# A change to a kernel

A Trainium2 kernel in raw Bass. Each change is traced through the code before it is run; then its result is given, and at the end why.

## The inputs

From the reference program:

~~~python
D_MODEL = 1024
BATCH = 1
SEQ = 256
DEPTH = 1
DEC_BATCH = 1
DEC_SEQ = 1024
PAST_LEN = 128
A_HEADS = 8
A_HEAD_DIM = 64
A_WIDTH = A_HEADS * A_HEAD_DIM
A_CONV = 5
A_CHUNK = 64
B_GROUPS = ((128, 1), (512, 4), (2048, 16))
B_HEADS_PER_GROUP = 4
B_HEADS = B_HEADS_PER_GROUP * len(B_GROUPS)
B_HEAD_DIM = 64
B_WIDTH = B_HEADS * B_HEAD_DIM
B_OUT_WIDTH = B_HEADS_PER_GROUP * B_HEAD_DIM
B_BLOCK = 64
N_EXPERTS = 16
D_EXPERT = 1024
CAPACITY_FACTOR = 2
EPS = 1e-6
NEG = -1e30
SPLIT_POINTS = (3 * A_WIDTH,
                4 * A_WIDTH,
                4 * A_WIDTH + 2 * A_HEADS,
                4 * A_WIDTH + 4 * A_HEADS,
                4 * A_WIDTH + 4 * A_HEADS + 3 * B_WIDTH)
IN_WIDTH = 4 * A_WIDTH + 4 * A_HEADS + 3 * B_WIDTH + 2 * D_MODEL
kernel_name = "hybrid_deltanet_dilated_attn_ec_moe_encoder"
_drawn_inputs = setup_inputs
def setup_inputs(seed: int = 0) -> dict:
    key = jax.random.key(seed)
    ks = jax.random.split(key, 20)
    f32 = jnp.float32
    nrm = lambda k, shape, scale: jax.random.normal(k, shape, f32) * scale
    dt0 = jnp.exp(jax.random.uniform(ks[6], (DEPTH, 2, A_HEADS), f32, math.log(1e-3), math.log(1e-1)))
    return {
        "x_prompt": nrm(ks[0], (BATCH, SEQ, D_MODEL), 1.0),
        "x_sample": nrm(ks[1], (DEC_BATCH, DEC_SEQ, D_MODEL), 1.0),
        "norm_mix": 1.0 + nrm(ks[2], (DEPTH, D_MODEL), 0.02),
        "w_in": nrm(ks[3], (DEPTH, D_MODEL, IN_WIDTH), D_MODEL ** -0.5),
        "conv_w": nrm(ks[4], (DEPTH, A_CONV, 3 * A_WIDTH), A_CONV ** -0.5),
        "a_log": jnp.log(jax.random.uniform(ks[5], (DEPTH, 2, A_HEADS), f32, 1.0, 16.0)),
        "dt_bias": dt0 + jnp.log(-jnp.expm1(-dt0)),
        "a_norm": 1.0 + nrm(ks[7], (DEPTH, A_HEAD_DIM), 0.02),
        "w_proj_a": nrm(ks[8], (DEPTH, A_WIDTH, D_MODEL), A_WIDTH ** -0.5),
        "w_proj_b": nrm(ks[9], (DEPTH, B_OUT_WIDTH, D_MODEL), B_OUT_WIDTH ** -0.5),
        "w_out": nrm(ks[10], (DEPTH, D_MODEL, D_MODEL), D_MODEL ** -0.5),
        "norm_ffn": 1.0 + nrm(ks[11], (DEPTH, D_MODEL), 0.02),
        "w_router": nrm(ks[12], (DEPTH, D_MODEL, N_EXPERTS), D_MODEL ** -0.5),
        "w_gate": nrm(ks[13], (DEPTH, N_EXPERTS, D_MODEL, D_EXPERT), D_MODEL ** -0.5),
        "w_up": nrm(ks[14], (DEPTH, N_EXPERTS, D_MODEL, D_EXPERT), D_MODEL ** -0.5),
        "w_down": nrm(ks[15], (DEPTH, N_EXPERTS, D_EXPERT, D_MODEL), D_EXPERT ** -0.5),
        "norm_final": 1.0 + nrm(ks[16], (D_MODEL,), 0.02),
    }
def setup_inputs(seed=0):
    import zlib
    import numpy as np
    out = dict(_drawn_inputs(seed))
    spreads = {}
    factors = {'norm_mix': 2.969, 'a_norm': 4.656, 'norm_ffn': 3.375, 'norm_final': 2.861}
    for name, (base, spread) in spreads.items():
        noise = np.random.default_rng([zlib.crc32(name.encode()), seed]).standard_normal(out[name].shape)
        drawn = base * np.exp(spread * noise) if base else spread * noise
        out[name] = __import__('jax').numpy.asarray(drawn.astype(out[name].dtype))
    for name, factor in factors.items():
        out[name] = (out[name] * factor).astype(out[name].dtype)
    return out
~~~

## The kernel

This version passes the check below. Parts that the changes do not touch are left out, as marked.

~~~python
from contextlib import ExitStack, contextmanager
from dataclasses import dataclass
import numpy as np
import concourse.bass as bass
from concourse import mybir
ALU = mybir.AluOpType
ACT = mybir.ActivationFunctionType
F32 = mybir.dt.float32
U32 = mybir.dt.uint32
AX = mybir.AxisListType
P = 128
D = 1024
KT = D // P
TS, TP = 1024, 256
T = TS + TP
NT = T // P
# ... lines 17 to 26 left out
    held = []
# ... lines 28 to 51 left out
        mm = pe.matmul(out, stationary[a], moving[b], start=(first and n == 0), stop=(last and n == len(pairs) - 1))
# ... lines 53 to 62 left out
    sb = lambda n, d: ctx.enter_context(nc.sbuf_tensor(n, [P, 2, KT, P], d))
    sem = nc.alloc_semaphore
# ... lines 65 to 67 left out
        sb = lambda n, s, d=F32: ctx.enter_context(nc.sbuf_tensor(n, s, d))
        ps = lambda n, s: ctx.enter_context(nc.psum_tensor(n, s, F32))
        sem = ctx.enter_context(signals(nc))
# ... lines 71 to 182 left out
        sb = lambda n, s, d=F32: ctx.enter_context(nc.sbuf_tensor(n, s, d))
        ps = lambda n, s: ctx.enter_context(nc.psum_tensor(n, s, F32))
        sem = ctx.enter_context(signals(nc))
# ... lines 186 to 197 left out
        eps = sb("ch_eps", [P, 1])
# ... lines 199 to 442 left out
    low = n if ORDER[n] >= TS // P else n + 1
# ... lines 444 to 448 left out
def keep_busy(pe, bank, ident, count):
    for _ in range(count):
        pe.matmul(bank, ident[:], ident[:], start=True, stop=True)
def phase_attention(nc, io, dr, ident, spare, begun):
    with ExitStack() as ctx:
        sb = lambda n, s, d=F32: ctx.enter_context(nc.sbuf_tensor(n, s, d))
        ps = lambda n, s: ctx.enter_context(nc.psum_tensor(n, s, F32))
        sem = ctx.enter_context(signals(nc))
# ... lines 457 to 460 left out
        bias = sb("at_bias", [P, BIASES, GH, WIN])
# ... lines 462 to 627 left out
                def exponentials(u):
                    t, g = u // 3, u % 3
                    b = t % LOADED_AHEAD
                    act.wait_ge(max_done, u + 1)
                    if u >= 2:
                        act.wait_ge(exp_done, u - 1)
                    act.activation(negmax[:, u % 2, :], stage[:, b, g, GH * HD:GH * HD + GH], ACT.Copy, scale=-1.0).then_inc(neg_done, 1)
                    act.wait_ge(neg_done, u + 1)
                    if u >= 3:
                        act.wait_ge(turned_done, u - 2)
                    for slot, h in enumerate(UNIT_HEADS):
                        e = act.activation(p[:, u % 3, slot, :], s[:, u % 2, slot, :], ACT.Exp, bias=negmax[:, u % 2, h:h + 1],
                                           accum_out=stage[:, b, g, GH * HD + GH + h:GH * HD + GH + h + 1])
                    e.then_inc(exp_done, 1)
# ... lines 642 to 712 left out
def phase_tokens(nc, io, dr, nT, nT_lo, ident, wbuf, w_ready):
    with ExitStack() as ctx:
        sb = lambda n, s, d=F32: ctx.enter_context(nc.sbuf_tensor(n, s, d))
        ps = lambda n, s: ctx.enter_context(nc.psum_tensor(n, s, F32))
        sem = ctx.enter_context(signals(nc))
# ... lines 718 to 722 left out
        bias = sb("dc_bias", [P, 2, HEADS])
# ... lines 724 to 733 left out
        rows = sb("sc_rows", [P, 2, 2 * NH, CH])
        cols = sb("sc_cols", [P, 2, 5, NH])
# ... lines 736 to 1105 left out
        for d, k, rows in parts:
# ... lines 1107 to 1129 left out
        for form, src in ((0, xt), (1, x)):
# ... lines 1131 to 1138 left out
RING = 4
# ... lines 1140 to 1147 left out
LOADED_EARLY = 2
LOADS = 7
LT, AT, QT, KD = range(4)
DELTA_SHAPES = dict(la=[P, 4, NH, CH], blk=[P, 2, NH, BLK], kv=[P, 2, NH, HD], cols=[P, 5, NH])
# ... lines 1152 to 1157 left out
        half = slice(HD * d, HD * d + HD)
# ... lines 1159 to 1171 left out
        for dst, name in zip(self.masks, ("mask16", "mask32", "spread", "eye64")):
# ... lines 1173 to 1179 left out
    sb = lambda n, shape: ctx.enter_context(nc.sbuf_tensor(n, shape, F32))
# ... lines 1181 to 1183 left out
def phase_delta(nc, io, dr, ident, begun, load_ahead):
    with ExitStack() as ctx:
        sb = lambda n, s, d=F32: ctx.enter_context(nc.sbuf_tensor(n, s, d))
        ps = lambda n, s: ctx.enter_context(nc.psum_tensor(n, s, F32))
        sem = ctx.enter_context(signals(nc))
# ... lines 1189 to 1191 left out
        cols = [*begun.cols, *(sb(f"dl_cols{r}", DELTA_SHAPES["cols"]) for r in range(LOADED_EARLY, RING))]
# ... lines 1193 to 1437 left out
EXPERTS = 16
CAP_S, CAP_P = 2 * TS // EXPERTS, 2 * TP // EXPERTS
SLOTS = CAP_S + CAP_P
HALF = 512
MIXER_WEIGHTS = 4
def shared_weights(nc, ctx, io):
    held = ctx.enter_context(nc.sbuf_tensor("weights", [P, HELD, KT, PIECE], F32))
    wide = [held[:, n:n + 2].rearrange("p s k c -> p (s k c)").rearrange("p (k c) -> p k c", c=D) for n in range(0, HELD, 2)]
    mixer = wide[0], wide[1][:, 0:2], wide[2:]
    mixer_ready = nc.alloc_semaphore("mixer_weights_ready")
    w_loaded = [nc.alloc_semaphore(f"expert_weights_{n}_loaded") for n in range(HELD)]
    def load_mixer(engine):
        rows = lambda w: w.rearrange("(k p) c -> p k c", p=P)
# ... lines 1451 to 1465 stand in the diff
        sem = ctx.enter_context(signals(nc))
        wa, wb, wo = weights
# ... lines 1468 to 1470 left out
        eps = sb("mg_eps", [P, 1])
# ... lines 1472 to 1478 left out
        st = sb("mg_st", [P, 2, 128])
# ... lines 1480 to 1484 left out
        mix_t = sb("mg_mix_t", [P, KT, P])
        x2 = sb("mg_x2", [P, 2, D])
        sqx = sb("mg_sqx", [P, D])
# ... lines 1488 to 1517 stand in the diff
            @block.sync
            def _(sp):
# ... lines 1520 to 1535 left out
                for c in range(NT + LAST):
                    if has(c + 1):
                        load(c + 1)
                    if has(c - 4):
# ... lines 1540 to 1544 left out
                        sp.dma_start(dr["hn"][r, :], hn[:, t % 2]).then_inc(hn_stored[t % 2], 16)
                    if has(c - 1):
                        t = c - 1
# ... lines 1548 to 1569 stand in the diff
                    pool.wait_ge(inputs[b], 64 * (t // 2 + 1))
# ... lines 1571 to 1577 left out
                    pool.tensor_tensor(heads, heads, bc_head(st[:, b, 0:HEADS]), ALU.mult).then_inc(S["on1"], 1)
                    pool.wait_ge(S["on1"], t + 1)
                    pool.tensor_tensor(heads, heads, again[:].unsqueeze(1).to_broadcast([P, HEADS, HD]), ALU.mult).then_inc(S["on2"], 1)
# ... lines 1581 to 1586 stand in the diff
                pe.wait_ge(weights_ready, 16 * MIXER_WEIGHTS)
# ... lines 1588 to 1622 left out
                def turn_in(t):
                    pe.wait_ge(S["on_done"], t + 1)
                    pe.wait_ge(S["ob_done"], t + 1)
                    if t >= 1:
# ... lines 1627 to 1632 stand in the diff
                        mm = pe.transpose(in_turned[:, 4 + k, :], ob[:, t % 2, k * P:(k + 1) * P], ident[:])
                    mm.then_inc(S["on_turned"], 1)
                def logits(t):
                    pe.wait_ge(S["hn_t"], t + 1)
                    if t >= 1:
                        pe.wait_ge(S["lexp"], t)
                    pe.wait_ge(S["on_t"], min(t + 4, NT))
# ... lines 1640 to 1645 stand in the diff
                    if has(c - 3):
# ... lines 1647 to 1678 stand in the diff
                        if t >= 1:
                            act.wait_ge(S["sqx"], t)
                        act.activation(sqx[:], x2[:, b], ACT.Square, accum_out=st[:, b, 64:65]).then_inc(S["sqx"], 1)
                        act.wait_ge(S["sqx"], t + 1)
# ... lines 1683 to 1695 stand in the diff
# ... lines 1696 to 1701 left out
                        act.activation(st[:, b, 0:8], st[:, b, 8:16], ACT.Exp, scale=-0.5).then_inc(S["rstd_on"], 1)
                        act.wait_ge(S["dm"], c + 1)
                        act.activation(st[:, b, 16:28], st[:, b, 16:28], ACT.Exp).then_inc(S["eatt"], 1)
# ... lines 1705 to 1710 stand in the diff
                        if t >= 2:
                            act.wait_ge(S["y_done"], 4 * (t - 1))
                        act.copy(mixin_t[:, t % 2], in_turned[:, 0:6, :]).then_inc(S["on_t"], 1)
            @block.vector
            def _(dve):
                dve.wait_ge(S["const"], 48)
                dve.wait_ge(S["eps"], 2)
                def one(name, at, ins):
                    ins.then_inc(S[name], 1)
                    dve.wait_ge(S[name], at)
# ... lines 1721 to 1729 left out
                    dve.tensor_tensor(gb_part[:], y[:, 1, :], gates[:, t % 3, D + h * 512:D + h * 512 + 512], ALU.mult).then_inc(S["gb"], 1)
                    dve.wait_ge(S["ga"], n)
                    dve.wait_ge(S["gb"], n)
                    one("mixed", n, dve.tensor_tensor(mix[:, b, cols], mix[:, b, cols], gb_part[:], ALU.add))
# ... lines 1734 to 1762 left out
                def residual(t, h):
                    b, cols = t % 2, slice(h * 512, h * 512 + 512)
                    if h == 0:
                        dve.wait_ge(x_loaded[b], 16 * (t // 2 + 1))
                        if t >= 2:
                            dve.wait_ge(S["hn"], t - 1)
                            dve.wait_ge(x2_stored[b], 16 * (t // 2))
                    dve.wait_ge(S["out_done"], 2 * t + h + 1)
                    dve.tensor_tensor(x2[:, b, cols], out[:, h, :], xin[:, b, cols], ALU.add).then_inc(S["x2"], 1)
                def normed(t):
                    b = t % 2
                    dve.wait_ge(S["rstd_x"], t + 1)
                    if t >= 2:
                        dve.wait_ge(S["hn_turned"], t - 1)
                        dve.wait_ge(hn_stored[b], 16 * (t // 2))
                    dve.scalar_tensor_tensor(out=hn[:, b], in0=x2[:, b], scalar=st[:, b, 66:67], in1=fgain[:], op0=ALU.mult, op1=ALU.mult).then_inc(S["hn"], 1)
                def highest(t):
                    o = t % 2
                    dve.wait_ge(S["logits"], t + 1)
                    one("lmax", t + 1, dve.tensor_reduce(st[:, o, 68:69], logit, AX.X, ALU.max))
                    dve.tensor_scalar(st[:, o, 69:70], st[:, o, 68:69], -1.0, None, ALU.mult).then_inc(S["lneg"], 1)
                def affinities(t):
                    o = t % 2
# ... lines 1786 to 1810 stand in the diff
                        normed(c - 4)
                    if has(c - 5):
                        affinities(c - 5)
                    if has(c - 2):
# ... lines 1815 to 1857 stand in the diff
HELD = 8
SPLIT = 5
# ... lines 1860 to 1879 stand in the diff
        ub = sb("ex_ub", [P, 2, SLOTS])
        yb = sb("ex_yb", [P, 2, SLOTS])
# ... lines 1882 to 1894 left out
        g_acc = ps("ex_g_acc", [P, 2, 512])
# ... lines 1896 to 1899 left out
# ... lines 1900 to 1908 stand in the diff
        xp_turned, xpt_hi, xpt_lo = sem("ex_xp_turned"), sem("ex_xpt_hi"), sem("ex_xpt_lo")
# ... lines 1910 to 1921 left out
        H = NT // FINAL_SLOTS
        LAST_ROWS = ((CAP_S, ys, gain_s), (CAP_P, yp, gain_p))
        def opens(e):
            return e % GANG == GANG - 1 and e + 1 < EXPERTS
# ... lines 1926 to 1942 stand in the diff
                sp.wait_ge(xp_turned, 2 * GANGS)
# ... lines 1944 to 1952 left out
# ... lines 1953 to 1969 stand in the diff
                    if e >= 1:
                        pool.wait_ge(scattered, 32 * e)
# ... lines 1972 to 1979 stand in the diff
                    if e % GANG == 1 and e // GANG + 1 < GANGS:
                        gather_prompt(e // GANG + 1)
# ... lines 1982 to 1992 left out
            def _(pe):
# ... lines 1994 to 2046 left out
                def turn_back(e, n):
# ... lines 2048 to 2056 left out
                            pe.wait_ge(xt_lo, 2 * (e + 2))
                    for k in range(KT):
                        mm = pe.transpose(turned[0:slots.stop - slots.start, k // 4, (k % 4) * P:(k % 4 + 1) * P], yt[:, k, slots], ident[:])
                    mm.then_inc(y_turned, 1)
                turn_in_prompt(0)
                pe.wait_ge(xpt_lo, 2)
                turn_in(0)
                for e in range(EXPERTS):
# ... lines 2065 to 2087 left out
            def _(act):
                def round_weights(i):
                    if i >= NP * EXPERTS:
                        return
                    act.wait_ge(w_loaded[i % HELD], 16 * (i // HELD + 1))
                    if i >= SPLIT:
                        act.wait_ge(used, i - SPLIT + 1)
                    act.copy(w_hi[:, i % SPLIT], held[:, i % HELD]).then_inc(w_rounded, 1)
# ... lines 2096 to 2135 left out
                def round_h(e, j):
                    act.wait_ge(h_done, 4 * e + j + 1)
# ... lines 2138 to 2145 stand in the diff
                    act.activation(dst[:, 0:HALF], turned[0:rows, 0, :], ACT.Copy, scale=gain[:, e:e + 1]).then_inc(ys_act, 1)
                def final_square(t):
# ... lines 2148 to 2152 left out
                    act.activation(squares, xall[:, t, :], ACT.Square, accum_out=ss[:, 0, t:t + 1]).then_inc(fn_sumsq, 1)
# ... lines 2154 to 2164 stand in the diff
                            down_half(e - 1, 3)
# ... lines 2166 to 2205 left out
            def _(dve):
                def split_weights(i):
                    if i >= NP * EXPERTS:
                        return
                    dve.wait_ge(w_rounded, i + 1)
                    rest(dve, w_lo[:, i % SPLIT], held[:, i % HELD], w_hi[:, i % SPLIT]).then_inc(w_split, 1)
# ... lines 2212 to 2240 left out
                def y_columns(e, j):
                    dve.wait_ge(yb_out, 4 * e + j + 1)
                    if j == 0 and e >= 1:
                        dve.wait_ge(y_turned, 2 * e)
# ... lines 2245 to 2252 stand in the diff
                    dve.tensor_scalar(dst[:, HALF:], turned[0:rows, 1, :], gain[:, e:e + 1], None, ALU.mult).then_inc(ys_dve, 1)
                def final_inverse(h):
                    cols = slice(H * h, H * h + H)
# ... lines 2256 to 2264 left out
                def add_rows(n):
# ... lines 2266 to 2268 left out
                    for half in range(2):
                        cols = slice(HALF * half, HALF * half + HALF)
                        last = dve.scalar_tensor_tensor(out=buf[:, cols], in0=turned[0:rows, half, :], scalar=gain[:, LAST_E:], in1=buf[:, cols], op0=ALU.mult, op1=ALU.add)
                    last.then_inc(rows_added, 1)
                def scale_rows(n):
# ... lines 2274 to 2276 left out
                    dve.tensor_scalar(here(1), here(0), 1.0 / D, EPS, ALU.mult, ALU.add).then_inc(rows_mean, 1)
                    dve.wait_ge(rows_mean, n + 1)
# ... lines 2279 to 2288 stand in the diff
                            y_columns(e - 1, 3)
# ... lines 2290 to 2323 left out
def layer(nc, io, y):
    dram = lambda n, s, d=F32: nc.dram_tensor(n, s, d, kind="Internal").ap()
    dr = dict(
        qkv_ch=dram("qkv_ch", [STEPS, HD, A_TILES * P // HD, CH]), qkv_tok=dram("qkv_tok", [T, A_TILES * P]),
        qk_att=dram("qk_att", [A_TILES * P, QK_COLS]), proj_tok=dram("proj_tok", [T, TOK_COLS]),
        cols=dram("cols", [T, 2 * COLS]), rows=dram("rows", [2, STEPS, 2 * HEADS, CH]),
# ... lines 2330 to 2336 stand in the diff
            with nc.sbuf_tensor("tk_w", [P, KT, TOK_BLOCK], F32) as token_w:
                token_w_ready = nc.alloc_semaphore("tk_w_ready")
                with ExitStack() as ctx:
                    weights = channel_weights(nc, ctx)
# ... lines 2341 to 2343 left out
        with ExitStack() as ctx:
            mixer, mixer_ready, load_mixer, held, w_loaded, load_expert = shared_weights(nc, ctx, io)
            with ExitStack() as delta_ctx:
# ... lines 2347 to 2354 stand in the diff
    tri = np.stack([same & (i[:, None] <= i[None]), same & (i[:, None] >= i[None]), same], 1)
# ... lines 2356 to 2358 left out
    return dict(ident=f(np.eye(P)), tri=f(tri), norm_power=f(power), headsum=f(same), att_distance=f(attention_distances()), **delta_constants())
# ... lines 2360 to 2377 left out
def kernel(**inputs):
# ... lines 2379 to 2382 left out
    io = {n[3:]: nc.dram_tensor(n, a.shape, mybir.dt.from_np(a.dtype), kind="ExternalInput").ap() for n, a in arrays.items()}
# ... lines 2384 to 2387 left out
~~~

## The check

Each version is built for the chip and then run in the instruction-level simulator with its race detector on. The run must end, and the outputs must be finite and agree with the reference within bounds. A version can fail by a data race, a semaphore race, a deadlock, NaN or inf, wrong values, a read of memory that it has not written, or a refusal by the build. The simulator fills memory that was never written with NaN and refuses most reads of bytes that still belong to an earlier tile.

## Change 1, to the kernel above

~~~diff
--- before.py
+++ after.py
@@ -1451,15 +1451,36 @@
         for dst, src in ((mixer[0], rows(io["w_proj_a"])), (mixer[1], rows(io["w_proj_b"])),
                          (mixer[2][0], rows(io["w_out"])[:, 0:4]), (mixer[2][1], rows(io["w_out"])[:, 4:])):
             engine.dma_start(dst, src).then_inc(mixer_ready, 16)
-    def load_expert(engine):
-        for n in range(HELD):
+    def load_expert(engine, pieces):
+        for n in pieces:
             engine.dma_start(held[:, n], io["w_expert"][0, n]).then_inc(w_loaded[n], 16)
     return mixer, mixer_ready, load_mixer, held, w_loaded, load_expert
+GANG = 4
+GANGS = EXPERTS // GANG
 LAST = 5
 ROUNDS = CAP_S // 8
 PROMPT_ROUNDS = CAP_P // 8
-HALVES = {"low": slice(0, EXPERTS), "high": slice(32, 32 + EXPERTS), "prompt": slice(64, 64 + EXPERTS)}
-def phase_merge(nc, io, dr, ident, weights, weights_ready, load_ahead):
+LOW_TILES = 5
+LOW_W, HIGH_W = LOW_TILES * P, TS - LOW_TILES * P
+ROWS_H, ROWS_P = slice(0, EXPERTS), slice(32, 32 + EXPERTS)
+LOW_AT_ONCE = {9: (0, 1, 2), 10: (1, 2, 3), 11: (1, 2, 3)}
+class Routing:
+    def __init__(self, nc, ctx):
+        sb = lambda n, s, d=F32: ctx.enter_context(nc.sbuf_tensor(n, s, d))
+        self.sample_idx = sb("rt_sample_idx", [CAP_S, EXPERTS], U32)
+        self.gang_idx = sb("rt_gang_idx", [GANG * CAP_P, GANGS], U32)
+        self.prompt_idx = sb("rt_prompt_idx", [CAP_P, EXPERTS], U32)
+        self.gain_s = sb("rt_gain_s", [CAP_S, EXPERTS])
+        self.gain_p = sb("rt_gain_p", [CAP_P, EXPERTS])
+        self.xs = sb("rt_xs", [CAP_S, D])
+        self.xp = sb("rt_xp", [GANG * CAP_P, D])
+        self.gathered = nc.alloc_semaphore("rt_gathered")
+        self.prompt_gathered = nc.alloc_semaphore("rt_prompt_gathered")
+    def gather(self, engine, dr, e):
+        return engine.indirect_dma_start(out=self.xs[:], out_offset=None, in_=dr["hn"], in_offset=bass.IndirectOffsetOnAxis(ap=self.sample_idx[:, e:e + 1], axis=0)).then_inc(self.gathered, 16)
+    def gather_prompt(self, engine, dr, g):
+        return engine.indirect_dma_start(out=self.xp[:], out_offset=None, in_=dr["hn"], in_offset=bass.IndirectOffsetOnAxis(ap=self.gang_idx[:, g:g + 1], axis=0)).then_inc(self.prompt_gathered, 16)
+def phase_merge(nc, io, dr, ident, weights, weights_ready, load_ahead, routing):
     with ExitStack() as ctx:
         sb = lambda n, s, d=F32: ctx.enter_context(nc.sbuf_tensor(n, s, d))
         ps = lambda n, s: ctx.enter_context(nc.psum_tensor(n, s, F32))
@@ -1488,30 +1509,35 @@
         hn = sb("mg_hn", [P, 2, D])
         hn_t = sb("mg_hn_t", [P, KT, P])
         aff = sb("mg_aff", [P, NT, EXPERTS])
-        afft = sb("mg_afft", [64 + EXPERTS, 512])
-        val = sb("mg_val", [64 + EXPERTS, CAP_S])
-        idx = sb("mg_idx", [64 + EXPERTS, CAP_S], U32)
+        low_aff = sb("mg_low_aff", [EXPERTS, LOW_W])
+        low_val = sb("mg_low_val", [EXPERTS, CAP_S])
+        low_idx = sb("mg_low_idx", [EXPERTS, CAP_S], U32)
+        high_aff = sb("mg_high_aff", [32 + EXPERTS, HIGH_W])
+        high_val = sb("mg_high_val", [32 + EXPERTS, CAP_S])
+        high_idx = sb("mg_high_idx", [32 + EXPERTS, CAP_S], U32)
         low_at = sb("mg_low_at", [EXPERTS, CAP_S])
         high_at = sb("mg_high_at", [EXPERTS, CAP_S])
-        high_val = sb("mg_high_val", [EXPERTS, CAP_S])
         from_low = sb("mg_from_low", [EXPERTS, CAP_S])
         best = sb("mg_best", [EXPERTS, CAP_S])
-        chosen = sb("mg_chosen", [EXPERTS, CAP_S], U32)
+        prompt_at = sb("mg_prompt_at", [EXPERTS, CAP_P])
+        prompt_val = sb("mg_prompt_val", [EXPERTS, CAP_P])
+        unused = sb("mg_unused", [P, 1])
         y = ps("mg_y", [P, 2, 512])
         out = ps("mg_out", [P, 2, 512])
         wide_turned = ps("mg_wide_turned", [P, KT, P])
         in_turned = ps("mg_in_turned", [P, KT, P])
         logit = in_turned[:, 6, 0:EXPERTS]
+        aff_turned = in_turned[:, 7, :]
+        listed = y[:, 0, :]
         S = {n: sem(f"mg_{n}") for n in (
             "osum", "sq", "sumsq", "ln_on", "rstd_on", "on1", "on2", "silu", "on_done", "m1", "m2", "dm", "eatt", "ed", "den", "rden", "wgt", "wv", "ob_done",
             "sig", "on_turned", "on_t", "y_done", "ga", "gb", "mixed", "mix_turned", "mix_t", "out_done", "x2", "sqx", "ln_x", "rstd_x", "hn", "hn_turned", "hn_t",
-            "logits", "lmax", "lneg", "lexp", "lrec", "aff", "sample_turned", "prompt_turned", "afft", "merge", "const", "eps")}
+            "logits", "lmax", "lneg", "lexp", "lrec", "aff", "aff_turned", "aff_taken", "ranked", "low_ranked", "merge", "chosen", "prompt_listed", "listed", "handed", "const", "eps", "ln_ready")}
         inputs = [sem(f"mg_inputs{b}") for b in range(2)]
         gates_in = [sem(f"mg_gates_in{b}") for b in range(3)]
         x_loaded = [sem(f"mg_x_loaded{b}") for b in range(2)]
         x2_stored = [sem(f"mg_x2_stored{b}") for b in range(2)]
         hn_stored = [sem(f"mg_hn_stored{b}") for b in range(2)]
-        chosen_stored = sem("mg_chosen_stored")
         def has(tile):
             return 0 <= tile < NT
         with nc.Block() as block:
@@ -1548,22 +1574,19 @@
                         if t >= 2:
                             sp.wait_ge(S["x2"], 2 * (t - 1))
                         sp.dma_start(xin[:, t % 2], io["x"][t * P:t * P + P, :]).then_inc(x_loaded[t % 2], 16)
-                    if c == NT + 2:
+                    if c == NT + 1:
+                        sp.wait_ge(S["y_done"], 4 * NT)
+                        load_ahead(sp, range(HELD // 2))
+                    if c == NT + 3:
                         sp.wait_ge(S["out_done"], 2 * NT)
-                        load_ahead(sp)
-                sp.wait_ge(S["merge"], MERGE_STEPS)
-                sp.dma_start(dr["idx"][:, 0:CAP_S], chosen[:]).then_inc(chosen_stored, 16)
-                sp.dma_start(dr["gate"][:, 0:CAP_S], best[:]).then_inc(chosen_stored, 16)
-                sp.dma_start(dr["idx"][:, CAP_S:], idx[HALVES["prompt"], CAP_S - CAP_P:]).then_inc(chosen_stored, 16)
-                sp.dma_start(dr["gate"][:, CAP_S:], val[HALVES["prompt"], CAP_S - CAP_P:]).then_inc(chosen_stored, 16)
-                sp.wait_ge(chosen_stored, 64)
+                        load_ahead(sp, range(HELD // 2, HELD))
                 for b in range(2):
                     sp.wait_ge(x2_stored[b], 16 * NT // 2)
                     sp.wait_ge(hn_stored[b], 16 * NT // 2)
             @block.gpsimd
             def _(pool):
                 pool.memset(eps[:], EPS).then_inc(S["eps"], 1)
-                pool.memset(afft[:], -1.0).then_inc(S["eps"], 1)
+                pool.memset(high_aff[:], -1.0).then_inc(S["eps"], 1)
                 pool.wait_ge(S["const"], 48)
                 for t in range(NT):
                     b = t % 2
@@ -1581,6 +1604,11 @@
                     pool.wait_ge(S["on2"], t + 1)
                     pool.wait_ge(S["silu"], t + 1)
                     pool.tensor_tensor(on[:, b], on[:, b], z[:, b], ALU.mult).then_inc(S["on_done"], 1)
+                for b in range(2):
+                    pool.wait_ge(hn_stored[b], 16 * NT // 2)
+                pool.wait_ge(S["handed"], 2)
+                routing.gather_prompt(pool, dr, 0)
+                routing.gather(pool, dr, 0)
             @block.tensor
             def _(pe):
                 pe.wait_ge(S["const"], 48)
@@ -1627,6 +1655,7 @@
                         pe.wait_ge(S["on_t"], t)
                     if t >= 4:
                         pe.wait_ge(S["lexp"], t - 3)
+                        pe.wait_ge(S["aff_taken"], t - 3)
                     for k in range(4):
                         pe.transpose(in_turned[:, k, :], on[:, t % 2, k * P:(k + 1) * P], ident[:])
                     for k in range(2):
@@ -1640,6 +1669,14 @@
                     for k in range(KT):
                         mm = pe.matmul(logit, hn_t[:, k, :], wr[:, k, :], start=(k == 0), stop=(k == KT - 1))
                     mm.then_inc(S["logits"], 1)
+                def turn_affinities(t):
+                    pe.wait_ge(S["aff"], t + 1)
+                    if t >= 1:
+                        pe.wait_ge(S["aff_taken"], t)
+                    rows = ROWS_P if t >= TS // P else ROWS_H
+                    pe.matmul(aff_turned[rows, :], aff[:, t, :], ident[:], start=True, stop=True).then_inc(S["aff_turned"], 1)
+                def wait_busy(count):
+                    keep_busy(pe, y[:, 1, 0:P], ident, count)
                 for c in range(NT + LAST):
                     if has(c - 2):
                         project_in(c - 2, 0)
@@ -1647,32 +1684,55 @@
                         turn_mix(c - 3)
                     if has(c - 2):
                         project_in(c - 2, 1)
+                    if 0 <= c - 5 < TS // P:
+                        turn_affinities(c - 5)
                     if has(c - 3):
                         project_out(c - 3, 0)
-                    if c - 5 == TS // P - 1:
-                        pe.wait_ge(S["aff"], TS // P)
-                        pe.wait_ge(S["mixed"], 2 * NT)
-                        for t in range(TS // P):
-                            rows = HALVES["low" if t < 4 else "high"]
-                            mm = pe.matmul(y[rows, 0, (t % 4) * P:(t % 4 + 1) * P], aff[:, t, :], ident[:], start=True, stop=True)
-                        mm.then_inc(S["sample_turned"], 1)
+                    if c == NT + 3:
+                        pe.wait_ge(S["gb"], 2 * NT)
+                        wait_busy(BUSY_NORMED)
                     if has(c - 4):
                         turn_normed(c - 4)
+                    if c == NT + 3:
+                        wait_busy(BUSY_COPY)
                     if has(c - 1):
                         turn_in(c - 1)
                     if has(c - 3):
                         project_out(c - 3, 1)
                     if has(c - 4):
+                        if 0 <= c - 5 < TS // P:
+                            pe.wait_ge(S["aff_taken"], c - 4)
                         logits(c - 4)
-                pe.wait_ge(S["aff"], NT)
                 for t in range(TS // P, NT):
-                    mm = pe.matmul(y[HALVES["prompt"], 1, (t - TS // P) * P:(t - TS // P + 1) * P], aff[:, t, :], ident[:], start=True, stop=True)
-                mm.then_inc(S["prompt_turned"], 1)
+                    turn_affinities(t)
+                    wait_busy(BUSY_TURNED)
+                wait_busy(BUSY_RANKS)
+                pe.wait_ge(S["prompt_listed"], 2)
+                few = ident[0:EXPERTS, 0:EXPERTS]
+                pe.matmul(listed[0:CAP_P, 32:48], prompt_at[:], few, start=True, stop=True)
+                for q in range(GANG):
+                    pe.matmul(listed[q * CAP_P:(q + 1) * CAP_P, 48:48 + GANGS], prompt_at[:], ident[0:EXPERTS, q:EXPERTS:GANG], start=True, stop=True)
+                pe.matmul(listed[0:CAP_P, 64:80], prompt_val[:], few, start=True, stop=True).then_inc(S["listed"], 1)
+                pe.wait_ge(S["merge"], MERGE_STEPS)
+                pe.matmul(listed[0:CAP_S, 0:16], low_at[:], few, start=True, stop=True)
+                pe.matmul(listed[0:CAP_S, 16:32], best[:], few, start=True, stop=True).then_inc(S["listed"], 1)
+                wait_busy(BUSY_GATHER)
             @block.scalar
             def _(act):
                 act.wait_ge(S["const"], 48)
                 act.wait_ge(S["eps"], 2)
+                def exponentials(t):
+                    o = t % 2
+                    act.wait_ge(S["lneg"], t + 1)
+                    act.activation(st[:, o, 72:88], logit, ACT.Exp, bias=st[:, o, 69:70], accum_out=st[:, o, 70:71]).then_inc(S["lexp"], 1)
+                def mix_out(t):
+                    act.wait_ge(S["mix_turned"], t + 1)
+                    act.copy(mix_t[:], wide_turned[:]).then_inc(S["mix_t"], 1)
+                last_sample = NT + 2
                 for c in range(NT + LAST):
+                    if c == last_sample:
+                        exponentials(c - 5)
+                        mix_out(c - 3)
                     if has(c - 4):
                         t, b = c - 4, c % 2
                         act.wait_ge(S["x2"], 2 * (t + 1))
@@ -1683,13 +1743,10 @@
                         act.activation(st[:, b, 65:66], st[:, b, 64:65], ACT.Ln, bias=eps[:], scale=1.0 / D).then_inc(S["ln_x"], 1)
                         act.wait_ge(S["ln_x"], t + 1)
                         act.activation(st[:, b, 66:67], st[:, b, 65:66], ACT.Exp, scale=-0.5).then_inc(S["rstd_x"], 1)
-                    if has(c - 5):
-                        t, o = c - 5, 1 - c % 2
-                        act.wait_ge(S["lneg"], t + 1)
-                        act.activation(st[:, o, 72:88], logit, ACT.Exp, bias=st[:, o, 69:70], accum_out=st[:, o, 70:71]).then_inc(S["lexp"], 1)
-                    if has(c - 3):
-                        act.wait_ge(S["mix_turned"], c - 2)
-                        act.copy(mix_t[:], wide_turned[:]).then_inc(S["mix_t"], 1)
+                    if has(c - 5) and c != last_sample:
+                        exponentials(c - 5)
+                    if has(c - 3) and c != last_sample:
+                        mix_out(c - 3)
                     if has(c):
                         b = c % 2
                         act.wait_ge(inputs[b], 64 * (c // 2 + 1))
@@ -1705,6 +1762,8 @@
                     if has(c - 4):
                         act.wait_ge(S["hn_turned"], c - 3)
                         act.copy(hn_t[:], wide_turned[:]).then_inc(S["hn_t"], 1)
+                    if c == last_sample:
+                        act.activation(unused[:], eps[:], ACT.Ln).then_inc(S["ln_ready"], 1)
                     if has(c - 1):
                         t = c - 1
                         act.wait_ge(S["on_turned"], t + 1)
@@ -1786,25 +1845,35 @@
                     dve.wait_ge(S["lexp"], t + 1)
                     one("lrec", t + 1, dve.reciprocal(st[:, o, 71:72], st[:, o, 70:71]))
                     dve.tensor_scalar(aff[:, t, :], st[:, o, 72:88], st[:, o, 71:72], None, ALU.mult).then_inc(S["aff"], 1)
-                steps = [0]
-                def afft_step(ins):
-                    steps[0] += 1
-                    one("afft", steps[0], ins)
-                def sample_in():
-                    dve.wait_ge(S["sample_turned"], 1)
-                    for half in ("low", "high"):
-                        afft_step(dve.tensor_copy(afft[HALVES[half], :], y[HALVES[half], 0, :]))
-                def prompt_in():
-                    dve.wait_ge(S["prompt_turned"], 1)
-                    afft_step(dve.tensor_copy(afft[HALVES["prompt"], 0:TP], y[HALVES["prompt"], 1, 0:TP]))
-                def eight_best(r):
-                    rows = slice(0, 32 + EXPERTS) if r < ROUNDS - PROMPT_ROUNDS else slice(0, 64 + EXPERTS)
-                    cols = slice(8 * r, 8 * r + 8)
-                    afft_step(dve.max(out=val[rows, cols], in_=afft[rows]))
-                    dve.max_index(out=idx[rows, cols], in_max=val[rows, cols], in_values=afft[rows])
-                    afft_step(dve.match_replace(out=afft[rows], in_to_replace=val[rows, cols], in_values=afft[rows], imm_value=-1.0))
-                taken = 0
-                for c in range(NT + LAST):
+                def take_affinities(t):
+                    dve.wait_ge(S["aff_turned"], t + 1)
+                    if t < LOW_TILES:
+                        dst, src = low_aff[:, t * P:(t + 1) * P], aff_turned[ROWS_H, :]
+                    elif t < TS // P:
+                        dst, src = high_aff[ROWS_H, (t - LOW_TILES) * P:(t - LOW_TILES + 1) * P], aff_turned[ROWS_H, :]
+                    else:
+                        dst, src = high_aff[ROWS_P, (t - TS // P) * P:(t - TS // P + 1) * P], aff_turned[ROWS_P, :]
+                    one("aff_taken", t + 1, dve.tensor_copy(dst, src))
+                low_rounds, high_rounds = [0], [0]
+                def low_best(count):
+                    for r in range(low_rounds[0], low_rounds[0] + count):
+                        cols = slice(8 * r, 8 * r + 8)
+                        one("low_ranked", 2 * r + 1, dve.max(out=low_val[:, cols], in_=low_aff[:]))
+                        dve.max_index(out=low_idx[:, cols], in_max=low_val[:, cols], in_values=low_aff[:])
+                        if r < ROUNDS - 1:
+                            one("low_ranked", 2 * r + 2, dve.match_replace(out=low_aff[:], in_to_replace=low_val[:, cols], in_values=low_aff[:], imm_value=-1.0))
+                    low_rounds[0] += count
+                def high_best(count):
+                    for r in range(high_rounds[0], high_rounds[0] + count):
+                        rows = ROWS_H if r < ROUNDS - PROMPT_ROUNDS else slice(0, ROWS_P.stop)
+                        cols = slice(8 * r, 8 * r + 8)
+                        one("ranked", 2 * r + 1, dve.max(out=high_val[rows, cols], in_=high_aff[rows]))
+                        dve.max_index(out=high_idx[rows, cols], in_max=high_val[rows, cols], in_values=high_aff[rows])
+                        if r < ROUNDS - 1:
+                            one("ranked", 2 * r + 2, dve.match_replace(out=high_aff[rows], in_to_replace=high_val[rows, cols], in_values=high_aff[rows], imm_value=-1.0))
+                    high_rounds[0] += count
+                for c in range(NT + 2):
+                    low_a, low_b, low_c = LOW_AT_ONCE.get(c, (0, 0, 0))
                     if has(c - 5):
                         highest(c - 5)
                     if has(c - 4):
@@ -1815,43 +1884,70 @@
                         gated(c - 2, 0)
                     if has(c):
                         statistics(c)
+                    low_best(low_a)
                     if has(c - 2):
                         gated(c - 2, 1)
+                    if has(c - 5):
+                        take_affinities(c - 5)
+                    low_best(low_b)
                     if has(c):
                         weighted(c)
-                    if c - 5 == TS // P - 1:
-                        sample_in()
                     if has(c - 3):
                         residual(c - 3, 0)
-                    for r in range(taken, {NT + 2: 2, NT + 3: 6}.get(c, taken)):
-                        eight_best(r)
-                        taken = r + 1
+                    low_best(low_c)
                     if has(c - 3):
                         residual(c - 3, 1)
-                prompt_in()
-                for r in range(taken, ROUNDS):
-                    eight_best(r)
-                low, high = HALVES["low"], HALVES["high"]
-                merges = [0]
+                last = TS // P - 1
+                highest(last)
+                affinities(last)
+                take_affinities(last)
+                high_best(2)
+                normed(NT - 2)
+                low_best(ROUNDS - low_rounds[0])
+                residual(NT - 1, 0)
+                high_best(4)
+                residual(NT - 1, 1)
+                high_best(1)
+                highest(NT - 2)
+                normed(NT - 1)
+                affinities(NT - 2)
+                take_affinities(NT - 2)
+                high_best(1)
+                highest(NT - 1)
+                high_best(1)
+                affinities(NT - 1)
+                dve.wait_ge(S["low_ranked"], 2 * ROUNDS - 1)
+                dve.tensor_copy(low_at[:], low_idx[:]).then_inc(S["merge"], 1)
+                dve.wait_ge(S["merge"], 1)
+                dve.tensor_scalar(low_at[:], low_at[:], float(LOW_W), None, ALU.subtract).then_inc(S["merge"], 1)
+                high_best(ROUNDS - PROMPT_ROUNDS - high_rounds[0])
+                take_affinities(NT - 1)
+                high_best(PROMPT_ROUNDS)
+                merges = [2]
                 def merge_step(ins):
                     merges[0] += 1
                     one("merge", merges[0], ins)
-                dve.tensor_scalar(idx[HALVES["prompt"], CAP_S - CAP_P:], idx[HALVES["prompt"], CAP_S - CAP_P:], TS, None, ALU.add)
-                dve.tensor_copy(low_at[:], idx[low, :])
-                dve.tensor_copy(high_at[:], idx[high, ::-1])
-                merge_step(dve.tensor_copy(high_val[:], val[high, ::-1]))
-                dve.tensor_scalar(high_at[:], high_at[:], 512.0, None, ALU.add)
-                merge_step(dve.tensor_tensor(from_low[:], val[low, :], high_val[:], ALU.is_ge))
-                dve.tensor_tensor(best[:], val[low, :], high_val[:], ALU.max)
+                opposite = high_val[ROWS_H, ::-1]
+                dve.tensor_copy(high_at[:], high_idx[ROWS_H, ::-1])
+                dve.tensor_copy(prompt_at[:], high_idx[ROWS_P, CAP_S - CAP_P:])
+                dve.tensor_copy(prompt_val[:], high_val[ROWS_P, CAP_S - CAP_P:]).then_inc(S["prompt_listed"], 1)
+                merge_step(dve.tensor_tensor(from_low[:], low_val[:], opposite, ALU.is_ge))
+                dve.tensor_scalar(prompt_at[:], prompt_at[:], float(TS), None, ALU.add).then_inc(S["prompt_listed"], 1)
                 merge_step(dve.tensor_tensor(low_at[:], low_at[:], high_at[:], ALU.subtract))
                 merge_step(dve.tensor_tensor(low_at[:], low_at[:], from_low[:], ALU.mult))
-                merge_step(dve.tensor_tensor(low_at[:], low_at[:], high_at[:], ALU.add))
-                merge_step(dve.tensor_copy(chosen[:], low_at[:]))
+                dve.tensor_tensor(best[:], low_val[:], opposite, ALU.max)
+                merge_step(dve.scalar_tensor_tensor(out=low_at[:], in0=low_at[:], scalar=float(LOW_W), in1=high_at[:], op0=ALU.add, op1=ALU.add))
+                dve.wait_ge(S["listed"], 1)
+                dve.tensor_copy(routing.gang_idx[:], listed[:, 48:48 + GANGS]).then_inc(S["handed"], 1)
+                dve.wait_ge(S["listed"], 2)
+                dve.tensor_copy(routing.sample_idx[:], listed[:, 0:16]).then_inc(S["handed"], 1)
+                dve.tensor_copy(routing.prompt_idx[:], listed[0:CAP_P, 32:48])
+                dve.tensor_copy(routing.gain_s[:], listed[:, 16:32])
+                dve.tensor_copy(routing.gain_p[:], listed[0:CAP_P, 64:80])
 MERGE_STEPS = 6
+BUSY_NORMED, BUSY_COPY, BUSY_TURNED, BUSY_RANKS, BUSY_GATHER = 16, 4, 4, 40, 20
 DE = 1024
 FT = DE // P
-GANG = 4
-GANGS = EXPERTS // GANG
 PIECE = 2 * P
 PIECES = [(kind, j) for j in range(4) for kind in ("gate", "up")] + [("down", j) for j in range(4)]
 NP = len(PIECES)
@@ -1860,20 +1956,14 @@
 AHEAD = 3
 LAST_E = EXPERTS - 1
 FINAL_SLOTS = NT // 2
-def phase_experts(nc, io, dr, ident, held, w_loaded, y):
+def phase_experts(nc, io, dr, ident, held, w_loaded, routing, y):
     with ExitStack() as ctx:
         sb = lambda n, s, d=F32: ctx.enter_context(nc.sbuf_tensor(n, s, d))
         ps = lambda n, s: ctx.enter_context(nc.psum_tensor(n, s, F32))
         sem = ctx.enter_context(signals(nc))
         w_hi = sb("ex_w_rounded", [P, SPLIT, KT, PIECE], F32R)
         w_lo = sb("ex_w_rest", [P, SPLIT, KT, PIECE], F32R)
-        sample_idx = sb("ex_sample_idx", [CAP_S, EXPERTS], U32)
-        gang_idx = sb("ex_gang_idx", [GANG * CAP_P, GANGS], U32)
-        prompt_idx = sb("ex_prompt_idx", [CAP_P, EXPERTS], U32)
-        gain_s = sb("ex_gain_s", [CAP_S, EXPERTS])
-        gain_p = sb("ex_gain_p", [CAP_P, EXPERTS])
-        xs = sb("ex_xs", [CAP_S, D])
-        xp = sb("ex_xp", [GANG * CAP_P, D])
+        sample_idx, prompt_idx, gain_s, gain_p, xs, xp = (routing.sample_idx, routing.prompt_idx, routing.gain_s, routing.gain_p, routing.xs, routing.xp)
         xpt = sb("ex_xpt", [P, KT, 2, GANG * CAP_P], F32R)
         xt = sb("ex_xt", [P, KT, 2, SLOTS], F32R)
         gb = sb("ex_gb", [P, 2, SLOTS])
@@ -1900,9 +1990,7 @@
         first_half = lambda banks: banks[:, :, 0:SLOTS]
         other_half = lambda banks: banks[:, :, SLOTS:2 * SLOTS]
         down_banks = lambda j: (y_acc, g_acc, y_acc, u_acc)[j]
-        idx_first, idx_ready = sem("ex_idx_first"), sem("ex_idx_ready")
-        gains_ready = sem("ex_gains_ready")
-        gathered, prompt_gathered, scattered = sem("ex_gathered"), sem("ex_prompt_gathered"), sem("ex_scattered")
+        gathered, prompt_gathered, scattered = routing.gathered, routing.prompt_gathered, sem("ex_scattered")
         w_rounded, w_split = sem("ex_w_rounded_done"), sem("ex_w_split")
         used = sem("ex_used")
         x_turned, xt_hi, xt_lo, xt_prompt = sem("ex_x_turned"), sem("ex_xt_hi"), sem("ex_xt_lo"), sem("ex_xt_prompt")
@@ -1926,17 +2014,6 @@
         with nc.Block() as block:
             @block.sync
             def _(sp):
-                columns = lambda a: a.rearrange("e n -> n e")
-                sp.dma_start(sample_idx[:, 0:1], columns(dr["idx"][0:1, 0:CAP_S])).then_inc(idx_first, 16)
-                for q in range(GANG):
-                    sp.dma_start(gang_idx[q * CAP_P:(q + 1) * CAP_P, 0:1], columns(dr["idx"][q:q + 1, CAP_S:])).then_inc(idx_first, 16)
-                sp.dma_start(sample_idx[:, 1:], columns(dr["idx"][1:, 0:CAP_S]), allow_slow_non_contiguous=True).then_inc(idx_ready, 16)
-                by_gang = dr["idx"].rearrange("(g q) n -> q n g", q=GANG)
-                for q in range(GANG):
-                    sp.dma_start(gang_idx[q * CAP_P:(q + 1) * CAP_P, 1:], by_gang[q, CAP_S:, 1:], allow_slow_non_contiguous=True).then_inc(idx_ready, 16)
-                sp.dma_start(prompt_idx[:], columns(dr["idx"][:, CAP_S:]), allow_slow_non_contiguous=True).then_inc(idx_ready, 16)
-                sp.dma_start(gain_s[:], columns(dr["gate"][:, 0:CAP_S]), allow_slow_non_contiguous=True).then_inc(gains_ready, 16)
-                sp.dma_start(gain_p[:], columns(dr["gate"][:, CAP_S:]), allow_slow_non_contiguous=True).then_inc(gains_ready, 16)
                 for i in range(HELD, NP * EXPERTS):
                     sp.wait_ge(w_split, i - HELD + 1)
                     sp.dma_start(held[:, i % HELD], io["w_expert"][i // NP, i % NP]).then_inc(w_loaded[i % HELD], 16)
@@ -1953,17 +2030,11 @@
             @block.gpsimd
             def _(pool):
                 def gather(e):
-                    if e == 0:
-                        pool.wait_ge(idx_first, 16 * (1 + GANG))
-                    if e == 1:
-                        pool.wait_ge(idx_ready, 16 * (2 + GANG))
-                    if e >= 1:
-                        pool.wait_ge(x_turned, 2 * e)
-                    pool.indirect_dma_start(out=xs[:], out_offset=None, in_=dr["hn"], in_offset=bass.IndirectOffsetOnAxis(ap=sample_idx[:, e:e + 1], axis=0)).then_inc(gathered, 16)
+                    pool.wait_ge(x_turned, 2 * e)
+                    routing.gather(pool, dr, e)
                 def gather_prompt(g):
-                    if g >= 1:
-                        pool.wait_ge(xp_turned, 2 * g)
-                    pool.indirect_dma_start(out=xp[:], out_offset=None, in_=dr["hn"], in_offset=bass.IndirectOffsetOnAxis(ap=gang_idx[:, g:g + 1], axis=0)).then_inc(prompt_gathered, 16)
+                    pool.wait_ge(xp_turned, 2 * g)
+                    routing.gather_prompt(pool, dr, g)
                 def scatter(e):
                     pool.wait_ge(ys_act, 2 * (e + 1))
                     pool.wait_ge(ys_dve, 2 * (e + 1))
@@ -1972,8 +2043,6 @@
                     for buf, ix in ((ys, sample_idx), (yp, prompt_idx)):
                         pool.indirect_dma_start(out=dr["x2"], out_offset=bass.IndirectOffsetOnAxis(ap=ix[:, e:e + 1], axis=0), in_=buf[:], in_offset=None,
                                                 compute_op=ALU.add).then_inc(scattered, 16)
-                gather(0)
-                gather_prompt(0)
                 for e in range(EXPERTS):
                     if e + 1 < EXPERTS:
                         gather(e + 1)
@@ -2138,8 +2207,6 @@
                     act.copy(ht[:, 2 * j:2 * j + 2, 0, :], h[:]).then_inc(ht_hi, 1)
                 def y_out(e, n):
                     act.wait_ge(y_turned, 2 * e + n + 1)
-                    if n == 0 and e == 0:
-                        act.wait_ge(gains_ready, 32)
                     if n == 0 and e >= 1:
                         act.wait_ge(scattered, 32 * e)
                     rows, dst, gain = ((CAP_S, ys, gain_s), (CAP_P, yp, gain_p))[n]
@@ -2154,11 +2221,12 @@
                 def final_root(h):
                     act.wait_ge(fn_inverse, h + 1)
                     act.activation(ss[:, 2, H * h:H * h + H], ss[:, 1, H * h:H * h + H], ACT.Sqrt).then_inc(fn_rstd, 1)
-                for i in range(AHEAD):
-                    round_weights(i)
+                round_weights(0)
                 round_prompt(0)
                 take_prompt(0)
                 round_x(0)
+                for i in range(1, AHEAD):
+                    round_weights(i)
                 for e in range(EXPERTS):
                     for n in range(NP):
                         if n == 0 and e >= 1:
@@ -2245,8 +2313,6 @@
                     dve.tensor_tensor(yt[:, 2 * j:2 * j + 2, :], first_half(down_banks(j)), yb[:], ALU.add).then_inc(y_sum, 1)
                 def y_out(e, n):
                     dve.wait_ge(y_turned, 2 * e + n + 1)
-                    if n == 0 and e == 0:
-                        dve.wait_ge(gains_ready, 32)
                     if n == 0 and e >= 1:
                         dve.wait_ge(scattered, 32 * e)
                     rows, dst, gain = ((CAP_S, ys, gain_s), (CAP_P, yp, gain_p))[n]
@@ -2279,10 +2345,11 @@
                     dve.reciprocal(here(1), here(1)).then_inc(rows_inverse, 1)
                     dve.wait_ge(rows_rstd, n + 1)
                     dve.scalar_tensor_tensor(out=buf[:], in0=buf[:], scalar=here(2), in1=fgain[0:rows], op0=ALU.mult, op1=ALU.mult).then_inc(rows_scaled, 1)
-                for i in range(AHEAD):
-                    split_weights(i)
+                split_weights(0)
                 rest_prompt(0)
                 rest_x(0)
+                for i in range(1, AHEAD):
+                    split_weights(i)
                 for e in range(EXPERTS):
                     for n in range(NP):
                         if n == 0 and e >= 1:
@@ -2330,7 +2397,6 @@
         v_att=dram("v_att", [3, V_ROWS, GH * HD]), att_out=dram("att_out", [T, 3 * OUT_W]),
         laq=dram("laq", [STEPS, P, 3 * NH * CH]), diag=dram("diag", [STEPS, P, NH * BLK]), blocks=dram("blocks", [2, STEPS, P, NH * BLK]),
         o_delta=dram("o_delta", [2, T, NH * HD]), x2=dram("x2", [T, D]), hn=dram("hn", [T, D]),
-        idx=dram("idx", [EXPERTS, SLOTS], U32), gate=dram("gate", [EXPERTS, SLOTS]),
     )
     with nc.sbuf_tensor("identity", [P, P], F32) as ident:
         with nc.sbuf_tensor("normed", [P, KT, T], F32R) as normed, nc.sbuf_tensor("normed_rest", [P, KT, T], F32R) as normed_lo:
@@ -2347,8 +2413,9 @@
                 begun = early_loads(nc, delta_ctx)
                 phase_attention(nc, io, dr, ident, held, begun)
                 phase_delta(nc, io, dr, ident, begun, load_mixer)
-            phase_merge(nc, io, dr, ident, mixer, mixer_ready, load_expert)
-            phase_experts(nc, io, dr, ident, held, w_loaded, y)
+            routing = Routing(nc, ctx)
+            phase_merge(nc, io, dr, ident, mixer, mixer_ready, load_expert, routing)
+            phase_experts(nc, io, dr, ident, held, w_loaded, routing, y)
 def constants():
     i = np.arange(P)
     same = i[:, None] // CH == i[None] // CH
~~~

### Trace

1. Hunks in order.
 - `load_expert(engine, pieces)`: `held`, `w_loaded`.
 - `GANG`, `LOW_W`=640, `HIGH_W`=384, `ROWS_H` 0–15, `ROWS_P` 32–47. `Routing` holds index, gain, `xs` and `xp` tiles plus two semaphores.
 - Merge tiles: `afft`/`val`/`idx` become `low_*` and `high_*`. PSUM views `aff_turned` (`in_turned` slot 7) and `listed` (`y` bank 0).
 - SP: two partial `load_ahead` calls; the index and gate stores are removed.
 - Pool: memset of `high_aff`; first gathers after `handed`.
 - PE: `turn_affinities`, `wait_busy`, the `listed` matmuls.
 - ACT: reordering at c=12; an `Ln` into `unused`.
 - DVE: `take_affinities`, `low_best`, `high_best`, a straight-line tail, a new merge, copies into `routing`.
 - Experts: index loads and `gains_ready` are removed, gathers go through `routing`, `AHEAD` loops move. `layer` builds `Routing`.

2. `load_ahead` pieces. Pieces 0–3 overlay `wide[0]` and `wide[1]`, which hold `wa` and `wb`. SP waits `y_done` 40, which is 4 per tile times 10 tiles, so the last `project_in` has read them. Pieces 4–7 overlay `wo`; `out_done` 20 covers it. At c=11 SP has already issued every load that `project_in(9)` needs, since the last input load of all, that for x tile 9, was at c=10. No cycle there.

3. Is `low_aff` complete before its first ranking? At c=9 the counts are (0, 1, 2). `take_affinities(4)` comes before `low_best(low_b)`, so five tiles, 640 columns, are in. The loop ranks 3+6+6=15 rounds and the tail does 1, making 16. `high_aff` is memset to -1.0 before `eps` reaches 2, which DVE awaits; its tiles 5, 6 and 7 fill 384 columns for rows 0–15. High rounds are 2+4+1+1+1=9, then 3, then 4, making 16. Every byte read is written.

4. Bank 1 of `in_turned` holds slots 4–7: turned `ob`, `logit` and `aff_turned`. For c=9, `turn_affinities(4)` follows `logits(4)` of c=8, which had waited `on_t` 8, so ACT's copy of `turn_in(7)` is done; `aff` 5 means the exponential has read the logits. `turn_in(8)` then waits `aff_taken` 5, and `logits(5)` waits `aff_taken` 5. The closing lines are `pe.wait_ge(S["aff_taken"], t - 3)` and `pe.wait_ge(S["aff_taken"], c - 4)`. In the tail, `turn_affinities(8)` needs `aff` 9, and DVE reads logits 9 only after `take_affinities(8)`. This bank is kept apart, with waits that only bank sharing would require.

5. Could the tail deadlock? DVE `highest(7)` needs `logits` 8 at PE c=11, which needs `aff_taken` 7, done in DVE's c=11. `affinities(7)` needs `lexp` 8, first on ACT at c=12, after `lneg` 8. PE c=12 runs `turn_mix(9)`, `turn_affinities(7)`, `project_out(9, 0)`, `turn_normed(8)`. ACT `mix_out(9)` precedes its wait for x2 of tile 8, which is already counted. DVE `normed(8)` then `residual(9, 0)` follow; PE c=13 waits `hn` for tile 9, and `normed(9)` comes after `highest(8)`. ACT finishes tiles 8 and 9 at c=13 and c=14. Everything advances.

6. DVE's end of ranking. At r=15 `high_best` runs `one("ranked", 31, dve.max(...))`, then `dve.max_index(out=high_idx[rows, cols], ...)` with no increment; `if r < ROUNDS - 1` skips `match_replace` and its wait. The next DVE instruction is `dve.tensor_copy(high_at[:], high_idx[ROWS_H, ::-1])`. Does anything order the read after the write of columns 120–127? The old loop always ran a waited `match_replace` after `max_index`; that wait went away for the last round. The reversed read begins at column 127, the bytes just being written. The Trainium skill (VectorE: DVE Perf Modes) says the DRAIN does not make a same-engine read-after-write safe, and that a semaphore or one intervening operation does. Neither is here, and both instructions start in quadrant 0 for input and output, so the held model does not delay the copy. This is an unordered read after write.

7. Does the low side have the same gap? The last low `max_index` is followed by `residual(9, 0)` and many waited operations before `dve.tensor_copy(low_at[:], low_idx[:])`. Closed by the later `ranked` waits on an engine with a strict FIFO queue. `low_at` itself has explicit `merge` waits of 1 and 2.

8. `listed` lives in one bank, `y[:, 0, :]`. PE writes prompt columns 32–79, increments `listed` to 1, waits `merge` 6, then writes columns 0–31. DVE, after `merge` reaches 6, waits `listed` 1 and runs `dve.tensor_copy(routing.gang_idx[:], listed[:, 48:48 + GANGS])` over all 128 partitions. Does PE wait for that read? PE's second gate is only `pe.wait_ge(S["merge"], MERGE_STEPS)`, met just before the read issues. No semaphore follows the read on PE's side; `handed` is waited on by Pool alone. So a TensorE write and a VectorE read of one bank and the same quadrants are unordered. The Trainium skill (PSUM — Partial Sum Buffer) states that this raises `PSUM_COLLISION` even at disjoint columns. A second fault.

9. Arithmetic of the merge. `low_at` is low-640; after subtracting high, multiplying by the mask, adding 640 and high, it gives low or high+640. Steps run 3 to 6, matching `MERGE_STEPS`. `prompt_at` gets +1024 after the copy has finished, by the wait on `merge` 3. Gang column g of block q takes row 4g+q through `ident[0:EXPERTS, q:EXPERTS:GANG]`, which is the former order. Block starts 0, 32, 64, 96 are legal output partitions.

10. Gathers. Pool waits `hn_stored` on both buffers and `handed` 2, so indices and DRAM rows are ready for expert 0. Later index columns come from the same copies. `prompt_idx` and the gains are copied after `handed`, and their readers are in the next block. The removed `gains_ready` waits therefore relied on data now written a block earlier. The code at the block boundary is not shown, but no fault is visible.

11. Expert start. `round_weights(0)`, then prompt and x, then the rest of `AHEAD`: DVE uses the same order, so `w_rounded` and `w_split` counts still pair.

12. Weighing. Building and progress look sound. Unordered accesses stand, among them the last `max_index` against the copy into `high_at`, met first in program order, and the PE write to `listed` against DVE's read of the same bank a little later. Neither needs a rare schedule. Wrong indices could follow, but a race report is expected to come first.

Verdict before the run: it fails with a data race (chance of passing: 9 in 100).

### Result

The version failed with a data race.

~~~text
RaceCondition: Single-core race (core 0)
READ(mg_high_idx) without proper synchronization with prior op WRITE(mg_high_idx) which is DVE instruction #1086, but this READ is only synchronized with DVE instructions through #1085.
Prior Instruction I-13831 : DVE MaxIndex wait:S[mg_ranked]>=31 out=[dt.uint32@mg_high_idx_set+120:[[128, 48], [1, 8]]] in=[dt.float32@mg_high_val_set+120:[[128, 48], [1, 8]], dt.float32@mg_high_aff_set:[[384, 48], [1, 384]]] 
Current Instruction I-13832 : DVE TensorCopy out=[dt.float32@mg_high_at_set:[[128, 16], [1, 128]]] in=[dt.uint32@mg_high_idx_set+127:[[128, 16], [-1, 128]]] 
~~~

## Trying a fix

Step 6 found it: DVE instruction #1086, I-13831, writes `mg_high_idx` columns 120–127 with no increment, and I-13832 reads them, synchronized only through #1085. A waited `ranked` increment must follow. Step 8's unordered `listed` bank also needs PE to wait for `handed` 1.

~~~diff
--- before.py
+++ after.py
@@ -1715,4 +1715,5 @@
                 pe.matmul(listed[0:CAP_P, 64:80], prompt_val[:], few, start=True, stop=True).then_inc(S["listed"], 1)
                 pe.wait_ge(S["merge"], MERGE_STEPS)
+                pe.wait_ge(S["handed"], 1)
                 pe.matmul(listed[0:CAP_S, 0:16], low_at[:], few, start=True, stop=True)
                 pe.matmul(listed[0:CAP_S, 16:32], best[:], few, start=True, stop=True).then_inc(S["listed"], 1)
@@ -1869,7 +1870,9 @@
                         cols = slice(8 * r, 8 * r + 8)
                         one("ranked", 2 * r + 1, dve.max(out=high_val[rows, cols], in_=high_aff[rows]))
-                        dve.max_index(out=high_idx[rows, cols], in_max=high_val[rows, cols], in_values=high_aff[rows])
+                        found = dve.max_index(out=high_idx[rows, cols], in_max=high_val[rows, cols], in_values=high_aff[rows])
                         if r < ROUNDS - 1:
                             one("ranked", 2 * r + 2, dve.match_replace(out=high_aff[rows], in_to_replace=high_val[rows, cols], in_values=high_aff[rows], imm_value=-1.0))
+                        else:
+                            one("ranked", 2 * r + 2, found)
                     high_rounds[0] += count
                 for c in range(NT + 2):
~~~

At r=15 `ranked` goes from 31 to 32 on the `max_index` itself, and DVE waits for 32 before it copies `high_idx`. PE waits `handed` 1, which DVE raises after `listed` 1 alone, so no cycle forms; the second `handed` increment follows `listed` 2, after PE's wait. The remaining risk is a later fault that the first report hid, in the early gathers or in left-out lines at the block boundary. Chance of passing: 82 in 100.

The patched version passed the check.

The run confirms that `ranked` 32 on the last `max_index` removes the reported race and that the wait on `handed` 1 causes no deadlock; the patched version was not run on a chip. The patch cures the fault. PE's last `listed` matmuls now also wait for DVE's copy into `gang_idx`, as the shared bank of step 8 requires. The two hunks ran together, so neither is proven alone, and the bank collision was never reported.

## Why change 1 failed

The deciding rule is on the Trainium skill's VectorE page: the DRAIN does not make a same-engine read-after-write safe; a semaphore does.

In the passing kernel, `afft_step(dve.match_replace(...))` ran in every round, the last included. Its waited increment stood between the final `max_index` and the first copy.

A chip would likely be harmed. The page measured a stale tail where a copy read the end of a tile that the previous Vector operation had just written, and the reversed copy here starts at such a tail.

The trace in hindsight. Step 6 decided it, and the message settles that doubt.

Step 7 is false in one detail: `low_at` has an explicit wait on `merge` 1 but none on 2. The second write takes `merge` to 2, and the first `merge_step` waits for 3 before `low_at` is read again, so its conclusion holds.

Step 8's second fault is genuine in the printed code, but no run reported it. PE, released by `merge` 6, writes columns 0–31 of `listed` while DVE may still read columns 48–51 of the same bank. The patched version orders the two by `pe.wait_ge(S["handed"], 1)`. DVE raises that count after `listed` 1 alone, so the wait can be met.

Step 2's claim about what `project_in(9)` needs rested on a left-out body. Step 10 rested on an unseen block boundary, and step 11 on left-out bodies.

To carry over. When a loop's last trip is made to skip a waited instruction, check that the unsignalled Vector write before it is still followed, ahead of the first read after the loop, by a wait on its own increment or on that of a later Vector compute instruction, or by an explicit drain. One intervening Vector operation also removed the stale read in the measurements on that page. A wait on an increment raised before the write, such as `ranked` 31 here, does not cover it.
